# Forgetting-attention phase: score products computed from float32r high and low parts, with the casting and splitting spread over ScalarE and GpSimd

A Trainium2 kernel in raw Bass, reviewed for correctness before it was run.

## The reference

~~~python
import math
import jax, jax.numpy as jnp
from jax import lax
import numpy as np
D_MODEL = 1024
BATCH = 1
SEQ = 1024
DEPTH = 2
N_A = DEPTH // 2
N_B = DEPTH - N_A
HEAD_DIM = 64
N_MAIN_HEADS = 12
D_MAIN = N_MAIN_HEADS * HEAD_DIM
N_MEM_HEADS = 4
D_MEMH = N_MEM_HEADS * HEAD_DIM
D_MIX = D_MAIN + D_MEMH
MEM_LEN = 256
D_DECAY_LORA = 64
D_AAA_LORA = 64
D_GATE_LORA = 160
D_SHIFT = 3 * D_MAIN + D_DECAY_LORA + D_AAA_LORA + D_GATE_LORA
D_IN_A = D_SHIFT + D_MEMH
D_IN_B = 2 * D_MAIN + D_MEMH
D_KV = 2 * D_MAIN + N_MAIN_HEADS
D_FF = 256 * (-(-8 * D_MODEL // (3 * 256)))
BLOCK_Q = 128
RMS_EPS = 1e-6
GN_EPS = 64e-5
ATTN_SCALE = HEAD_DIM ** -0.5
NEG_INF = -1e30
kernel_name = "rwkv7_fox_yoco_memory_hybrid"
def rms_norm(x, g, eps=RMS_EPS):
    xf = x.astype(jnp.float32)
    y = xf * lax.rsqrt(jnp.mean(xf * xf, axis=-1, keepdims=True) + eps)
    return (y * g.astype(jnp.float32)).astype(x.dtype)
def token_shift(u):
    return jnp.pad(u[:, :-1], ((0, 0), (1, 0), (0, 0)))
def split_heads(u, n):
    return u.reshape(u.shape[:-1] + (n, HEAD_DIM))
def swiglu(h, w_gate_up, w_down):
    gu = h @ w_gate_up
    return (jax.nn.silu(gu[..., :D_FF]) * gu[..., D_FF:]) @ w_down
def memory_attention(q_cols, mem, mem_norm_g, w_mem_kv, q_gain, k_gain):
    bsz, t = q_cols.shape[:2]
    q = rms_norm(split_heads(q_cols, N_MEM_HEADS), q_gain)
    kv = rms_norm(mem, mem_norm_g) @ w_mem_kv
    k = rms_norm(split_heads(kv[..., :D_MEMH], N_MEM_HEADS), k_gain)
    v = split_heads(kv[..., D_MEMH:], N_MEM_HEADS)
    s = jnp.einsum('bthd,bmhd->bhtm', q, k).astype(jnp.float32) * ATTN_SCALE
    p = jax.nn.softmax(s, axis=-1).astype(v.dtype)
    o = jnp.einsum('bhtm,bmhd->bthd', p, v)
    return o.reshape(bsz, t, D_MEMH)
def rwkv7_time_mix(u, mu, w0, w_up, a0, a_up, g_up, k_k, k_a, r_k, lnx_g, lnx_b):
    bsz, t = u.shape[:2]
    f32 = jnp.float32
    us = u + (token_shift(u) - u) * mu
    o = 0
    r = us[..., o:o + D_MAIN]; o += D_MAIN
    k = us[..., o:o + D_MAIN]; o += D_MAIN
    v = us[..., o:o + D_MAIN]; o += D_MAIN
    wd = us[..., o:o + D_DECAY_LORA]; o += D_DECAY_LORA
    ad = us[..., o:o + D_AAA_LORA]; o += D_AAA_LORA
    gd = us[..., o:o + D_GATE_LORA]
    w_log = -jax.nn.softplus(-(w0 + jnp.tanh(wd) @ w_up)) - 0.5
    decay = jnp.exp(-jnp.exp(w_log.astype(f32)))
    a = jax.nn.sigmoid(a0 + ad @ a_up)
    g = jax.nn.sigmoid(gd) @ g_up
    kk = split_heads((k * k_k).astype(f32), N_MAIN_HEADS)
    kk = kk * lax.rsqrt(jnp.maximum(jnp.sum(kk * kk, -1, keepdims=True), 1e-24))
    k = k * (1 + (a - 1) * k_a)
    rh, wh, kh, vh, ah = (split_heads(z.astype(f32), N_MAIN_HEADS) for z in (r, decay, k, v, a))
    def step(state, inp):
        r_t, w_t, k_t, v_t, kk_t, a_t = inp
        sa = jnp.einsum('bhvk,bhk->bhv', state, -kk_t)
        state = (state * w_t[:, :, None, :]
                 + sa[..., None] * (kk_t * a_t)[:, :, None, :]
                 + v_t[..., None] * k_t[:, :, None, :])
        return state, jnp.einsum('bhvk,bhk->bhv', state, r_t)
    xs = tuple(jnp.moveaxis(z, 1, 0) for z in (rh, wh, kh, vh, kk, ah))
    s0 = jnp.zeros((bsz, N_MAIN_HEADS, HEAD_DIM, HEAD_DIM), f32)
    _, y = lax.scan(step, s0, xs)
    y = jnp.moveaxis(y, 0, 1)
    mean = jnp.mean(y, -1, keepdims=True)
    var = jnp.mean(jnp.square(y - mean), -1, keepdims=True)
    yn = ((y - mean) * lax.rsqrt(var + GN_EPS)).reshape(bsz, t, D_MAIN)
    yn = yn * lnx_g.astype(f32) + lnx_b.astype(f32)
    bonus = jnp.sum(rh * kh * r_k.astype(f32), -1, keepdims=True) * vh
    out = (yn + bonus.reshape(bsz, t, D_MAIN)) * g.astype(f32)
    return out.astype(u.dtype)
def shared_kv(h, kv_norm_g, w_kv, b_f, k_gain):
    kvf = rms_norm(h, kv_norm_g) @ w_kv
    k = rms_norm(split_heads(kvf[..., :D_MAIN], N_MAIN_HEADS), k_gain)
    v = split_heads(kvf[..., D_MAIN:2 * D_MAIN], N_MAIN_HEADS)
    log_f = jax.nn.log_sigmoid((kvf[..., 2 * D_MAIN:] + b_f).astype(jnp.float32))
    c = jnp.cumsum(log_f, axis=1)
    return k, v, c
def forgetting_attention(q, k, v, c):
    t = q.shape[1]
    c_h = jnp.transpose(c, (0, 2, 1))
    outs = []
    for blk in range(t // BLOCK_Q):
        q0 = blk * BLOCK_Q
        q1 = q0 + BLOCK_Q
        s = jnp.einsum('bqhd,bkhd->bhqk', q[:, q0:q1], k[:, :q1]).astype(jnp.float32) * ATTN_SCALE
        s = s + c_h[:, :, q0:q1, None] - c_h[:, :, None, :q1]
        causal = jnp.arange(q1)[None, :] <= (q0 + jnp.arange(BLOCK_Q))[:, None]
        s = jnp.where(causal, s, NEG_INF)
        p = jax.nn.softmax(s, axis=-1).astype(v.dtype)
        outs.append(jnp.einsum('bhqk,bkhd->bqhd', p, v[:, :q1]))
    return jnp.concatenate(outs, axis=1)
def setup_inputs(seed: int = 0) -> dict:
    key = jax.random.key(seed)
    ks = iter(jax.random.split(key, 40))
    f32 = jnp.float32
    def nrm(shape, scale):
        return jax.random.normal(next(ks), shape, f32) * scale
    def gain(shape):
        return 1.0 + nrm(shape, 0.02)
    d = D_MODEL
    return {
        "x": nrm((BATCH, SEQ, d), 1.0),
        "mem": nrm((BATCH, MEM_LEN, d), 1.0),
        "mix_norm": gain((DEPTH, d)),
        "w_out": nrm((DEPTH, D_MIX, d), 0.5 * D_MIX ** -0.5),
        "mem_norm": gain((DEPTH, d)),
        "w_mem_kv": nrm((DEPTH, d, 2 * D_MEMH), d ** -0.5),
        "mem_q_gain": gain((DEPTH, HEAD_DIM)),
        "mem_k_gain": gain((DEPTH, HEAD_DIM)),
        "ffn_norm": gain((DEPTH, d)),
        "w_gate_up": nrm((DEPTH, d, 2 * D_FF), d ** -0.5),
        "w_down": nrm((DEPTH, D_FF, d), 0.5 * D_FF ** -0.5),
        "a_w_in": nrm((N_A, d, D_IN_A), d ** -0.5),
        "a_mu": jax.random.uniform(next(ks), (N_A, D_SHIFT), f32),
        "a_w0": nrm((N_A, D_MAIN), 0.5),
        "a_w_up": nrm((N_A, D_DECAY_LORA, D_MAIN), 0.1),
        "a_a0": nrm((N_A, D_MAIN), 0.5),
        "a_a_up": nrm((N_A, D_AAA_LORA, D_MAIN), 0.5 * D_AAA_LORA ** -0.5),
        "a_g_up": nrm((N_A, D_GATE_LORA, D_MAIN), D_GATE_LORA ** -0.5),
        "a_k_k": 0.85 + nrm((N_A, D_MAIN), 0.05),
        "a_k_a": 1.0 + nrm((N_A, D_MAIN), 0.05),
        "a_r_k": nrm((N_A, N_MAIN_HEADS, HEAD_DIM), 0.1),
        "a_lnx_g": gain((N_A, D_MAIN)),
        "a_lnx_b": nrm((N_A, D_MAIN), 0.02),
        "kv_norm": gain((d,)),
        "w_kv": nrm((d, D_KV), d ** -0.5),
        "b_f": 2.0 + nrm((N_MAIN_HEADS,), 0.5),
        "k_gain": gain((HEAD_DIM,)),
        "b_w_in": nrm((N_B, d, D_IN_B), d ** -0.5),
        "b_q_gain": gain((N_B, HEAD_DIM)),
    }
def reference(x, mem, mix_norm, w_out, mem_norm, w_mem_kv, mem_q_gain, mem_k_gain,
              ffn_norm, w_gate_up, w_down, a_w_in, a_mu, a_w0, a_w_up, a_a0, a_a_up,
              a_g_up, a_k_k, a_k_a, a_r_k, a_lnx_g, a_lnx_b, kv_norm, w_kv, b_f, k_gain,
              b_w_in, b_q_gain):
    bsz, t = x.shape[:2]
    def merge_and_ffn(x, l, main_out, mem_cols):
        mem_out = memory_attention(mem_cols, mem, mem_norm[l], w_mem_kv[l], mem_q_gain[l], mem_k_gain[l])
        x = x + jnp.concatenate([main_out, mem_out], axis=-1) @ w_out[l]
        return x + swiglu(rms_norm(x, ffn_norm[l]), w_gate_up[l], w_down[l])
    for i in range(N_A):
        l = i
        u = rms_norm(x, mix_norm[l]) @ a_w_in[i]
        main = rwkv7_time_mix(u[..., :D_SHIFT], a_mu[i], a_w0[i], a_w_up[i], a_a0[i], a_a_up[i],
                              a_g_up[i], a_k_k[i], a_k_a[i], a_r_k[i], a_lnx_g[i], a_lnx_b[i])
        x = merge_and_ffn(x, l, main, u[..., D_SHIFT:])
    k_sh, v_sh, c_sh = shared_kv(x, kv_norm, w_kv, b_f, k_gain)
    for j in range(N_B):
        l = N_A + j
        u = rms_norm(x, mix_norm[l]) @ b_w_in[j]
        q = rms_norm(split_heads(u[..., :D_MAIN], N_MAIN_HEADS), b_q_gain[j])
        o = forgetting_attention(q, k_sh, v_sh, c_sh).reshape(bsz, t, D_MAIN)
        main = o * jax.nn.sigmoid(u[..., D_MAIN:2 * D_MAIN])
        x = merge_and_ffn(x, l, main, u[..., 2 * D_MAIN:])
    return x
_drawn_inputs = setup_inputs
def setup_inputs(seed=0):
    import zlib
    import numpy as np
    out = dict(_drawn_inputs(seed))
    spreads = {}
    factors = {'mix_norm': 5.516,
     'mem_norm': 27.988,
     'mem_q_gain': 27.265,
     'mem_k_gain': 28.731,
     'ffn_norm': 20.93,
     'a_k_k': 64.0,
     'a_k_a': 3.89,
     'a_lnx_g': 64.0,
     'a_lnx_b': 64.0,
     'kv_norm': 50.464,
     'k_gain': 155.452,
     'b_q_gain': 51.049,
     'a_w0': 2.811,
     'a_w_up': 3.545,
     'b_f': 9.479}
    for name, (base, spread) in spreads.items():
        noise = np.random.default_rng([zlib.crc32(name.encode()), seed]).standard_normal(out[name].shape)
        drawn = base * np.exp(spread * noise) if base else spread * noise
        out[name] = __import__('jax').numpy.asarray(drawn.astype(out[name].dtype))
    for name, factor in factors.items():
        out[name] = (out[name] * factor).astype(out[name].dtype)
    return out
~~~

## The kernel before

This version passed the check below.

Parts that the change does not touch are left out, as marked.

~~~python
from contextlib import ExitStack
from collections import namedtuple
import math
import numpy as np
import concourse.bass as bass
from concourse import mybir
ALU = mybir.AluOpType
ACT = mybir.ActivationFunctionType
F32 = mybir.dt.float32
F32R = mybir.dt.float32r
AX_X = mybir.AxisListType.X
P = 128
D = 1024
KT = D // P
T = 1024
TT = T // P
HALF = 512
M = 256
HD = 64
D_MAIN = 768
PAIRS = D_MAIN // P
MEM_PAIRS = 2
D_FF = 2816
FT = D_FF // P
COLUMNS = FT // 2
FINISHED = [2, 3, 0, 1]
VISITS = 14
D_SHIFT = 2592
C = 64
RMS_EPS = 1e-6
GN_EPS = 64e-5
DECAY = math.exp(-0.5)
SCALE = HD ** -0.5
RAW = 4
RING = 7
HK = KT // 2
PROJ_PAIRS = ([(("keys", c), ("vt", PAIRS + c)) for c in range(PAIRS)] + [(("head", 0), ("head", 1))]
              + [(("head", 2 + i), ("gate", PAIRS + i)) for i in range(2)] + [(("head", 12), ("head", 13))]
              + [(("head", 4 + i), ("gate", PAIRS + 2 + i)) for i in range(2)] + [(("gate", 10), ("gate", 11))])
LEVELS = 5
# ... lines 41 to 72 left out
class Program:
# ... lines 74 to 78 left out
    def sem(self, name):
        s = self.nc.alloc_semaphore(f"{self.phase}_{name}")
# ... lines 81 to 94 left out
    def phase_over(self):
# ... lines 96 to 101 left out
        for s in self.cleared:
            self.nc.release_semaphore(s)
# ... lines 104 to 111 left out
    def sb(self, ctx, name, shape, dt=F32, side="left"):
        return ctx.enter_context(self.nc.sbuf_tensor(name, shape, dt, side=side))
# ... lines 114 to 258 left out
    def cast_block(self, act, j):
# ... lines 260 to 265 left out
        if j >= RING:
            act.wait_ge(self.block_done, j - RING + 1)
        self.nc.scalar.activation(self.whi[:, j % RING, 0:unit.sizes[b], :], self.block_source(j), ACT.Copy).then_inc(self.w_cast, 1)
    def plain_gemm(self, pe, u, banks, operand, kind="fm", width=T, before_k=None):
        nc = self.nc
# ... lines 271 to 315 left out
    def build(self):
        nc, ctx = self.nc, self.ctx
        with ctx:
# ... lines 319 to 323 left out
            self.ps = ctx.enter_context(nc.psum_tensor("ps", [P, 8, HALF], F32))
            dram = lambda name, shape: nc.dram_tensor(name, shape, F32, kind="Internal").ap()
# ... lines 326 to 333 left out
            self.w_raw = [ctx.enter_context(nc.semaphore(f"w_raw{r}")) for r in range(RAW)]
            self.w_gain = ctx.enter_context(nc.semaphore("w_gain"))
            self.strip_kept = ctx.enter_context(nc.semaphore("strip_kept"))
            self.fox_first = ctx.enter_context(nc.semaphore("fox_first"))
            self.fox_rest = ctx.enter_context(nc.semaphore("fox_rest"))
            self.gates_kept = ctx.enter_context(nc.semaphore("gates_kept"))
            self.x_last = [ctx.enter_context(nc.semaphore(f"x_last{r}")) for r in range(2)]
            self.w_sum = ctx.enter_context(nc.semaphore("w_sum"))
            self.w_cast = ctx.enter_context(nc.semaphore("w_cast"))
            self.w_hi = ctx.enter_context(nc.semaphore("w_hi"))
            self.w_lo = ctx.enter_context(nc.semaphore("w_lo"))
            self.block_done = ctx.enter_context(nc.semaphore("block_done"))
            self.params_in = ctx.enter_context(nc.semaphore("params_in"))
            self.out_stored = ctx.enter_context(nc.semaphore("out_stored"))
# ... lines 348 to 380 left out
    def phase_load(self):
        nc, ins, ps = self.nc, self.ins, self.ps
        with ExitStack() as scope:
# ... lines 384 to 441 left out
            def _(act):
# ... lines 443 to 446 left out
                for t in range(1, TT + M // P, 2):
                    act.wait_ge(turned, t + 1)
                    nc.scalar.activation(turned_to(t),
                                                         ps[:, 2 * (t % 4):2 * (t % 4) + 2, :].rearrange("p b (k c) -> p (b k) c", c=P), ACT.Copy).then_inc(odd_out, 1)
            @block.vector
            def _(dve):
# ... lines 453 to 495 left out
    def norm_act(self, act, gain, sq):
        for k in range(KT):
            self.nc.scalar.activation(self.hh[:, k, :], self.X[:, k, :], ACT.Copy, scale=self.param(gain, k)).then_inc(self.h_hi, 1)
        for k in range(KT):
            if k >= 2:
                act.wait_ge(self.added, max(k - 2, 1))
            self.nc.scalar.activation(sq[:, k % 2, :], self.X[:, k, :], ACT.Square).then_inc(self.squared, 1)
        act.wait_ge(self.sums, 1)
# ... lines 504 to 529 left out
    def phase_in_a(self, scope, kept):
        plan, nc = self.a_plan, self.nc
        with ExitStack() as ctx:
# ... lines 533 to 541 left out
            self.first_pair = {name: nc.alloc_semaphore(f"first_{name}") for name in (
# ... lines 543 to 551 left out
    def norm_and_gemm(self, block, name, plan, work, gain):
# ... lines 553 to 591 left out
        if has_mem:
            mem_of = [[i for i, (kind, c) in enumerate(plan) if kind in ("memk", "memv") and c[0] == l] for l in range(2)]
            mem_prep = {3: 0, mem_of[0][-1] + 1: 1}
            MEM_SUM, MEM_SPREAD = 4, 7
# ... lines 596 to 619 left out
        def first_products(pe, i, k):
# ... lines 621 to 628 left out
            elif (i, k) == (n - 3, 3):
# ... lines 630 to 632 left out
                for j in range(2):
                    mmul(ps[:, 6 + j, :], self.X[0:HD, 6, 0:P], lora[0:HD, at_half(j)], start=True, stop=True).then_inc(f["z_mm"], 1)
            elif (i, k) in ((n - 3, 6), (n - 2, 4)):
                p = i - (n - 3)
                if p:
                    pe.wait_ge(f["kk_used"], 2)
                for j in range(2):
                    if not p:
                        pe.wait_ge(f["z_act"], j + 1)
                    mmul(ps[:, 6 + j, :], self.X[HD:P, 6, p * P:(p + 1) * P], lora[HD:P, at_half(j)], start=True, stop=True).then_inc(f["a_mm"], 1)
            elif (i, k) == (n - 2, 0):
                pe.wait_ge(f["kk_rn"], 1)
# ... lines 645 to 652 left out
            elif (i, k) == (n - 1, 0):
                pe.wait_ge(f["rk_done"], 1)
                for j in range(2):
                    pe.wait_ge(f["a_act"], j + 3)
                    mmul(ps[:, 6 + j, :], self.const("pairsum"), tmp[:, at_half(j)], start=True, stop=True).then_inc(f["rk_sum"], 1)
        def first_activations(act, i):
            activate = nc.scalar.activation
# ... lines 660 to 667 left out
            elif i == n - 4:
                for j in range(2):
                    act.wait_ge(f["z_mm"], j + 1)
                    activate(cum[:, at_half(j)], ps[:, 6 + j, :], ACT.Sigmoid, bias=self.param("a_w0", 0)).then_inc(f["z_act"], 1)
                act.wait_ge(mem_lo, 2)
                for j in range(2):
                    act.wait_ge(f["a_mm"], j + 1)
                    activate(a0[:, at_half(j)], ps[:, 6 + j, :], ACT.Sigmoid, bias=self.param("a_a0", 0)).then_inc(f["a_act"], 1)
            elif i == n - 3:
                act.wait_ge(f["cum_done"], 1)
# ... lines 678 to 683 left out
                activate(tmp, a0, ACT.Identity, scale=self.param("a_k_a", 0), bias=self.param("one_minus_k_a", 0)).then_inc(f["rate_done"], 1)
                activate(self.X[:, 6, D_MAIN:D_MAIN + 16], chunks(dec)[:, :, C - 1], ACT.Copy).then_inc(f["decay_kept"], 1)
                for j in range(2):
                    act.wait_ge(f["a_mm"], j + 3)
                    activate(rates[:, 1, at_half(j)], ps[:, 6 + j, :], ACT.Sigmoid, bias=self.param("a_a0", 1)).then_inc(f["a_act"], 1)
            elif i == n - 2:
                landed(act, 19)
# ... lines 691 to 693 left out
        def first_features(dve, link, i):
# ... lines 695 to 699 left out
            elif i == n - 4:
                dve.wait_ge(f["kk_sum"], 2)
                ts(small[:, 0:32], ps[:, 6, 0:32], 1e-24, None, ALU.max).then_inc(sums_least, 1)
                dve.wait_ge(f["z_act"], 2)
                dve.wait_ge(runs_set, 1)
# ... lines 705 to 762 left out
        def _(pool):
            for j in range(split_from, split_to):
                if has_mem and j == self.first_block(s0 + MEM_SUM + 5):
                    pool.wait_ge(mem_ms, 1)
                    nc.gpsimd.tensor_tensor(self.mem_small[:, 2, :], self.mem_small[:, 1, :], self.const("minus_half")[:, 0:2], ALU.pow).then_inc(mem_rn, 1)
                self.split_block(pool, j)
            if has_mem:
                pool.wait_ge(sums_least, 1)
                for p in range(2):
                    nc.gpsimd.tensor_tensor(small[:, 32 + 16 * p:48 + 16 * p], small[:, 16 * p:16 * p + 16], self.const("minus_half"), ALU.pow).then_inc(f["kk_rn"], 1)
        @block.scalar
        def _(act):
            link = self.linker(act, soft)
            self.norm_act(act, gain, sq)
            for i, (kind, c) in enumerate(plan[:taken]):
# ... lines 778 to 807 left out
                for v in turned_after(i):
                    act.wait_ge(v_turned, before(v, "vt") + 1)
                    if v >= 3:
                        act.wait_ge(stored[v % 3], 16 * (v // 3))
                    nc.scalar.activation(evac[:, v % 3, :], self.bank2(3), ACT.Copy).then_inc(act_formed, 1)
                if i in heads:
                    act.wait_ge(head_sums, j + 1)
# ... lines 815 to 946 left out
    def phase_project(self):
        nc, ps, X, st, bh, bl, tokens = self.nc, self.ps, self.X, self.st, self.bh, self.bl, self.tokens
        u0, end = self.first["proj"], self.first["out1"]
        N = len(PROJ_PAIRS)
# ... lines 951 to 974 left out
        with ExitStack() as ctx:
# ... lines 976 to 988 left out
            def _(sp):
# ... lines 990 to 999 left out
                def first_operands():
# ... lines 1001 to 1003 left out
                    for r in range(2):
                        for i in range(2):
                            sp.wait_ge(stored[r][i], 16 * len(range(r or 2, max(wanted) + 1, 2)))
                    q0, k0, v0, gate0, decay0 = self.fox_operands(0)
                    sp.wait_ge(self.block_done, first(N) + 1)
                    sp.dma_start(q0, self.u_dram[0]).then_inc(self.fox_first, 16)
                    sp.dma_start(k0, self.kv_dram[0]).then_inc(self.fox_first, 16)
                    sp.wait_ge(self.block_done, first(N) + 3)
                    sp.dma_start(decay0, self.c_dram[0:2, :].partition_broadcast(P)).then_inc(self.fox_rest, 16)
# ... lines 1013 to 1153 left out
            def _(dve):
# ... lines 1155 to 1210 left out
                for p in range(1, N + 1):
# ... lines 1212 to 1236 left out
                    if p == 3:
                        dve.wait_ge(f_part, 3)
                        dve.wait_ge(f_in, 3)
                        nc.vector.scalar_tensor_tensor(out=two(f_log), in0=two(f_log), scalar=0.0, in1=f_soft,
                                                       op0=ALU.min, op1=ALU.subtract).then_inc(f_in, 1)
                        dve.wait_ge(f_in, 4)
                        nc.vector.tensor_tensor_scan(f_log, f_ones, f_log, 0.0, ALU.mult, ALU.add).then_inc(f_out, 1)
# ... lines 1244 to 1338 left out
    def phase_rwkv(self):
        nc, ins, ps = self.nc, self.ins, self.ps
        STEPS = T // 256
        S = PAIRS * STEPS
        NC = T // C
        with ExitStack() as ctx:
# ... lines 1345 to 1368 left out
            MV, TA, TB, MRB, TK, TV, MRK = range(7)
# ... lines 1370 to 1699 left out
            def _(act):
                copy = lambda out, x: nc.scalar.activation(out, x, ACT.Copy)
                def decay_sigmoid(p, j):
                    act.wait_ge(z_mm, 2 * p + j + 1)
                    act.wait_ge(cum_free, p)
                    nc.scalar.activation(cum[:, at_half(j)], side(j, True), ACT.Sigmoid, bias=self.param("a_w0", p)).then_inc(z_act, 1)
                def rate_sigmoid(p, j):
                    act.wait_ge(piece_mm, 5 * STEPS * (p - 1))
                    act.wait_ge(a_mm, 2 * p + j + 1)
                    nc.scalar.activation(a[:, p % 2, at_half(j)], side(j, True), ACT.Sigmoid, bias=self.param("a_a0", p)).then_inc(a_act, 1)
                def kk_square(p):
                    act.wait_ge(k_in, 16 * p)
# ... lines 1712 to 1728 left out
                def gate_copy(p, j):
                    act.wait_ge(g_mm, 2 * p + j + 1)
                    if p >= 2:
                        act.wait_ge(pair_done, p - 1)
                    copy(g[:, p % 2, at_half(j)], side(j, True)).then_inc(g_act, 1)
                def group_square(p, j):
                    act.wait_ge(y_added, STEPS * p + (3, 4)[j])
                    act.wait_ge(kk_sum, min(p + 3, PAIRS))
                    at = slice((0, 3 * 2 * P)[j], (3 * 2 * P, T)[j])
                    nc.scalar.activation(sq[:, at], y[:, p % 2, at], ACT.Square).then_inc(gn_sq, 1)
# ... lines 1739 to 1788 left out
                def u_copy(s, l):
# ... lines 1790 to 1795 left out
                    elif r == 16 and 2 <= w <= PAIRS:
                        act.wait_ge(kk_rn, min(w + 1, PAIRS))
                        act.wait_ge(gn_rn, w - 2)
                        width += 16
# ... lines 1800 to 1805 left out
                act.wait_ge(strip_scaled, 1)
                nc.scalar.activation(y[:, 1, :], y[:, 0, :], ACT.Copy, scale=self.param("one_minus_mu", strip)).then_inc(strip_kept, 1)
                for s in range(S + 2):
                    for l in range(1, LEVELS + 1):
# ... lines 1810 to 1826 left out
            def _(pool):
                def roots(buffer, done):
                    nc.gpsimd.tensor_tensor(buffer[:, 1, :], buffer[:, 0, :], self.const("minus_half"), ALU.pow).then_inc(done, 1)
                link = self.linker(pool, pool_link)
                mask = lambda name, n: self.const(name).rearrange("p (a c) -> p a c", a=1).broadcast_to([P, n, C])
                def make_join(n, l):
                    if l == 1:
                        pool.wait_ge(piece_dve, 6 * n + 1)
                    if n:
                        pool.wait_ge(u_done, u_count[n - 1, l])
                    nc.gpsimd.tensor_tensor(join[:, l - 1], lab[:, n % 2], mask(f"join{l}", 4), ALU.mult).then_inc(join_done, 1)
                def make_x0(n):
                    pool.wait_ge(piece_dve, 6 * n + 3)
                    eight = xx[:, n % 3].rearrange("p m u c -> p (m u) c")
                    nc.gpsimd.tensor_tensor(eight, eight, mask("ident64", 8), ALU.add).then_inc(x0, 1)
                def kk_roots(p):
                    pool.wait_ge(u_copied, u_count[u_at(STEPS * (p - 1), 2)])
# ... lines 1844 to 1849 left out
                def group_bonus(p):
                    pool.wait_ge(gn_formed, 2 * p + 2)
                    yp = y[:, p % 2, :]
                    nc.gpsimd.tensor_tensor(yp, yp, bonus[:, p % 3, :], ALU.add).then_inc(gn_bonus, 1)
                def group_out(p):
                    pool.wait_ge(gn_bonus, p + 1)
# ... lines 1856 to 1860 left out
                    if p == 4:
                        pool.wait_ge(g_mm, 2 * PAIRS)
                    nc.gpsimd.tensor_tensor(self.X[:, p, :], y[:, p % 2, :], g[:, p % 2, :], ALU.mult).then_inc(pair_done, 1)
                make_join(0, 1)
                make_x0(0)
# ... lines 1866 to 1890 left out
            def _(dve):
                link = self.linker(dve, self.vector_link)
                tt, stt, ts = nc.vector.tensor_tensor, nc.vector.scalar_tensor_tensor, nc.vector.tensor_scalar
                def prepare(p, stage, j=0):
# ... lines 1895 to 1916 left out
                    elif stage == "bonus":
# ... lines 1918 to 1920 left out
                        if p >= 3:
                            dve.wait_ge(pair_done, p - 2)
                        tt(bonus[:, p % 3, at_half(j)], value(p)[:, at_half(j)], side(j, p >= 1), ALU.mult).then_inc(bonus_done, 1)
                    elif stage == "b":
                        dve.wait_ge(kk_used, 2 * p + 2)
# ... lines 1926 to 1933 left out
                def group_norm(p, stage, j=0):
# ... lines 1935 to 1938 left out
                    elif stage == "scale":
                        dve.wait_ge(gn_bc, 2 * p + j + 1)
                        tt(yp[:, at_half(j)], yp[:, at_half(j)], side(j, p < PAIRS - 1), ALU.mult).then_inc(gn_scaled, 1)
                    elif stage == "bonus":
                        dve.wait_ge(gn_formed, 2 * p + 2)
# ... lines 1944 to 1997 left out
                def tail(o, i):
                    p, q = o // STEPS, o % STEPS
                    four = lambda x: x.rearrange("p (t b) c -> p b t c", t=2)
                    if i == "gh":
# ... lines 2002 to 2004 left out
                        decay = kept(p)[:, 4 * q:4 * q + 4].rearrange("p (t b c) -> p b t c", t=2, c=1).broadcast_to([P, 2, 2, C])
                        tt(four(hmat[:]), pair_banks(4, 4 * C, 0), decay, ALU.mult).then_inc(gh_ready, 1)
                    elif i == "rbar":
                        dve.wait_ge(gh_done, o + 1)
# ... lines 2009 to 2051 left out
                            dve.wait_ge(x0, n + 1)
                            dve.wait_ge(xx_added, xx_count[x] - 1)
                            if level < LEVELS:
                                now = xx[:, n % 3].rearrange("p m u c -> p m (u c)")
                                tt(now, now, ps[:, 0:2, 0:4 * C], ALU.add).then_inc(xx_added, 1)
                            else:
                                now = xx[:, n % 3, 1].rearrange("p u c -> p (u c)")
                                tt(now, now, ps[:, 1, 0:4 * C], ALU.add).then_inc(xx_added, 1)
                        if o >= 0 and l == 2:
                            tail(o, "gh")
                            tail(o, "rbar")
                        if o >= 0 and l in (4, 5):
                            tail(o, {4: 1, 5: 3}[l])
                        if s + 1 < S and l == 3:
                            piece(s + 1, 3)
                        side_work(s, l)
                        if s + 1 < S and l in (1, 5):
                            piece(s + 1, {1: 2, 5: 4}[l])
                        if o >= 0 and l >= 3:
                            tail(o, {3: 0, 4: 2, 5: "y"}[l])
                group_norm(PAIRS - 1, "ms")
                for j in range(2):
                    group_norm(PAIRS - 1, "scale", j)
                group_norm(PAIRS - 1, "bonus")
                group_norm(PAIRS - 1, "out")
        self.phase_over()
    def spread(self, cols, slot, tiles=TT):
        nc, ps = self.nc, self.ps
        for t in range(tiles):
            for h in range(2):
                mm = nc.tensor.matmul(ps[h * HD:(h + 1) * HD, 2 * slot + t // 4, (t % 4) * P:(t % 4 + 1) * P],
                                      cols[:, 2 * t + h:2 * t + h + 1].broadcast_to([P, HD]), self.const("ident"), start=True, stop=True)
        return mm
    def fox_operands(self, b):
        flat = lambda x: x.rearrange("p a c -> p (a c)").bitcast(F32)
        bh = self.bh
        return (flat(bh[:, 3 * b, 0:2, :]), flat(bh[:, 3 * b, 2:4, :]), flat(bh[:, 3 * b + 1, 0:2, :]), flat(bh[:, 3 * b + 1, 2:4, :]),
                bh[:, 3 * b + 2, :, :].rearrange("p (h a) c -> p h (a c)", h=2).bitcast(F32))
    def phase_fox(self):
        nc, ps = self.nc, self.ps
        with ExitStack() as ctx:
            sb = lambda n, shape: self.sb(ctx, f"fox_{n}", shape)
            self.phase_begins("fox")
            sg = self.sem
            q, k, v, gate, decay = zip(*(self.fox_operands(b) for b in range(2)))
            v = [x.rearrange("p (a c) -> p a c", a=TT) for x in v]
            decay_masked = sb("decay_masked", [P, 2, 2, T])
            prob, prob_t = sb("prob", [P, 2, 2, T]), sb("prob_t", [P, 2, 2, TT, P])
            least = sb("least", [P, 2, 2, 2])
            total, share = sb("total", [P, 2, 8]), sb("share", [P, 2, 8])
            scale = sb("scale", [P, 2, HALF])
            qk_in, rest_in, masked, mem_in = sg("qk_in"), sg("rest_in"), sg("masked"), sg("mem_in")
            scored, lowest, exped = sg("scored"), sg("lowest"), sg("exped")
            turned_d, turned_a, copied_d, copied_a = sg("turned_d"), sg("turned_a"), sg("copied_d"), sg("copied_a")
            shared, spread, scaled, summed, stored = sg("shared"), sg("spread"), sg("scaled"), sg("summed"), sg("stored")
            block = ctx.enter_context(nc.Block())
            units = [(p, t) for p in range(PAIRS) for t in (7, 3, 6, 2, 5, 1, 4, 0)]
            N = len(units)
            hs = (slice(0, HD), slice(HD, P))
            wide = lambda n: units[n][1] >= 4
            turns = lambda n: sum(2 if wide(m) else 1 for m in range(n))
            def rest_wait(engine, p):
                engine.wait_ge(rest_in if p else self.fox_rest, 48 * max(p, 1))
            @block.sync
            def _(sp):
                for p in range(1, PAIRS):
                    b = p % 2
                    if p >= 2:
                        sp.wait_ge(stored, 2 * (p - 1))
                    if p == 2:
                        sp.wait_ge(self.gates_kept, 2 * 16)
                    sp.dma_start(q[b], self.u_dram[p]).then_inc(qk_in, 16)
                    sp.dma_start(k[b], self.kv_dram[p]).then_inc(qk_in, 16)
                    sp.dma_start(decay[b], self.c_dram[2 * p:2 * p + 2, :].partition_broadcast(P)).then_inc(rest_in, 16)
                    sp.dma_start(v[b].rearrange("p a c -> p (a c)"), self.kv_dram[6 + p]).then_inc(rest_in, 16)
                    sp.dma_start(gate[b], self.u_dram[6 + p]).then_inc(rest_in, 16)
                    if p == 1:
                        for s in self.late_loads:
                            self.load_strip(sp, s)
                    sp.wait_ge(qk_in, 32 * p)
                    sp.wait_ge(rest_in, 48 * p)
                self.fetch_mem(sp, 1, 12, mem_in)
                sp.wait_ge(mem_in, 3 * 16 * MEM_PAIRS)
            @block.gpsimd
            def _(pool):
                future = self.const("future")
                for p in range(PAIRS):
                    rest_wait(pool, p)
                    if p >= 2:
                        pool.wait_ge(lowest, 2 * TT * (p - 1))
                    for _, t in units[TT * p:TT * (p + 1)]:
                        at = slice(t * P, (t + 1) * P)
                        for h in range(2):
                            nc.gpsimd.tensor_tensor(decay_masked[:, p % 2, h, at], decay[p % 2][:, h, at], future, ALU.add).then_inc(masked, 1)
            @block.tensor
            def _(pe):
                mmul = nc.tensor.matmul
                def scores(n):
                    p, t = units[n]
                    b = p % 2
                    if n % TT == 0:
                        pe.wait_ge(qk_in if p else self.fox_first, 32 * max(p, 1))
                    nk = (t + 1) * P
                    pe.wait_ge(lowest, 2 * n)
                    for c in range(0, nk, HALF):
                        w = min(HALF, nk - c)
                        for h in range(2):
                            mm = mmul(ps[:, 2 * h + c // HALF, 0:w], q[b][hs[h], t * P:(t + 1) * P], k[b][hs[h], c:c + w], start=True, stop=True)
                    mm.then_inc(scored, 1)
                def values(n):
                    p, t = units[n]
                    b = p % 2
                    if n % TT == 0:
                        rest_wait(pe, p)
                    pe.wait_ge(copied_d, turns(n + 1))
                    pe.wait_ge(copied_a, turns(n + 1))
                    if n % 4 == 0:
                        pe.wait_ge(stored, n // 4)
                    for j in range(t + 1):
                        for h in range(2):
                            mm = mmul(ps[hs[h], 6, n % 4 * P:(n % 4 + 1) * P], v[b][:, j, hs[h]], prob_t[:, n % 2, h, j, :], start=(j == 0), stop=(j == t))
                    if n % 4 == 3:
                        mm.then_inc(summed, 1)
                def turn(n, h):
                    p, t = units[n]
                    pe.wait_ge(exped, 2 * n + h + 1)
                    if wide(n):
                        pe.wait_ge(copied_d, turns(n) + h)
                        for j in range(4):
                            mm = nc.tensor.transpose(ps[:, 4, j * P:(j + 1) * P], prob[:, n % 2, h, j * P:(j + 1) * P], self.const("ident"))
                        mm.then_inc(turned_d, 1)
                        pe.wait_ge(copied_a, turns(n) + h)
                        for j in range(4, t + 1):
                            mm = nc.tensor.transpose(ps[:, 5, (j - 4) * P:(j - 3) * P], prob[:, n % 2, h, j * P:(j + 1) * P], self.const("ident"))
                        mm.then_inc(turned_a, 1)
                    else:
                        if h == 0:
                            pe.wait_ge(copied_d, turns(n))
                        else:
                            pe.wait_ge(copied_a, turns(n))
                        for j in range(t + 1):
                            mm = nc.tensor.transpose(ps[:, 4 + h, j * P:(j + 1) * P], prob[:, n % 2, h, j * P:(j + 1) * P], self.const("ident"))
                        mm.then_inc((turned_d, turned_a)[h], 1)
                def spread_shares(g):
                    pe.wait_ge(shared, g + 1)
                    for u in range(8):
                        mm = mmul(ps[hs[u % 2], 7, u // 2 * P:(u // 2 + 1) * P], share[:, g % 2, u:u + 1].broadcast_to([P, HD]),
                                  self.const("ident"), start=True, stop=True)
                    mm.then_inc(spread, 1)
                for i in range(N + 2):
                    if i < N:
                        scores(i)
                    if 1 <= i <= N:
                        turn(i - 1, 0)
                    if i >= 2:
                        values(i - 2)
                    if 1 <= i <= N:
                        turn(i - 1, 1)
                        if i % 4 == 0:
                            spread_shares(i // 4 - 1)
            @block.scalar
            def _(act):
                flat = lambda x: x.rearrange("p a c -> p (a c)")
                def turned_copy(n, h):
                    t = units[n][1]
                    if h == 0 and n >= 2:
                        act.wait_ge(copied_a, turns(n - 1))
                    if wide(n):
                        act.wait_ge(turned_a, turns(n) + h + 1)
                        nc.scalar.activation(flat(prob_t[:, n % 2, h, 4:t + 1, :]), ps[:, 5, 0:(t - 3) * P], ACT.Copy).then_inc(copied_a, 1)
                    elif h == 1:
                        act.wait_ge(turned_a, turns(n) + 1)
                        nc.scalar.activation(flat(prob_t[:, n % 2, h, 0:t + 1, :]), ps[:, 5, 0:(t + 1) * P], ACT.Copy).then_inc(copied_a, 1)
                for i in range(N + 1):
                    for h in range(2):
                        if i >= 1:
                            turned_copy(i - 1, h)
                        if i < N:
                            n, nk = i, (units[i][1] + 1) * P
                            act.wait_ge(lowest, 2 * n + h + 1)
                            if n >= 8 and n % 4 == 0 and h == 0:
                                act.wait_ge(shared, n // 4 - 1)
                            u = 2 * (n % 4) + h
                            nc.scalar.activation(prob[:, n % 2, h, 0:nk], prob[:, n % 2, h, 0:nk], ACT.Exp, bias=least[:, n % 2, h, 1:2], scale=-1.0,
                                                 accum_out=total[:, n // 4 % 2, u:u + 1]).then_inc(exped, 1)
            @block.vector
            def _(dve):
                link = self.linker(dve, self.vector_link)
                flat = lambda x: x.rearrange("p a c -> p (a c)")
                for i in range(N + 3):
                    n = i - 2
                    if 0 <= n < N and n % 4 == 3:
                        p, t = units[n]
                        dve.wait_ge(spread, n // 4 + 1)
                        for m in range(4):
                            last = nc.vector.tensor_tensor(scale[:, n // 4 % 2, m * P:(m + 1) * P], ps[:, 7, m * P:(m + 1) * P],
                                                           gate[p % 2][:, units[n - 3 + m][1] * P:(units[n - 3 + m][1] + 1) * P], ALU.mult)
                        last.then_inc(scaled, 1)
                    n = i
                    if n < N:
                        p, t = units[n]
                        nk = (t + 1) * P
                        dve.wait_ge(masked, 2 * (n + 1))
                        dve.wait_ge(scored, n + 1)
                        if n >= 2:
                            dve.wait_ge(turned_d, turns(n - 1))
                            dve.wait_ge(turned_a, turns(n - 1))
                    for h in range(2):
                        if n < N:
                            s = self.bank2(h)
                            if t:
                                link(nc.vector.tensor_tensor_reduce(
                                    out=prob[:, n % 2, h, 0:nk - P], in0=s[:, 0:nk - P], in1=decay[p % 2][:, h, 0:nk - P], scale=1.0, scalar=3e38,
                                    op0=ALU.add, op1=ALU.min, accum_out=least[:, n % 2, h, 0:1]))
                            nc.vector.tensor_tensor_reduce(
                                out=prob[:, n % 2, h, nk - P:nk], in0=s[:, nk - P:nk], in1=decay_masked[:, p % 2, h, nk - P:nk], scale=1.0,
                                scalar=least[:, n % 2, h, 0:1] if t else 3e38, op0=ALU.add, op1=ALU.min,
                                accum_out=least[:, n % 2, h, 1:2]).then_inc(lowest, 1)
                        m = n - 1
                        if 0 <= m < N:
                            tm = units[m][1]
# ... lines 2273 to 2292 left out
    def phase_mem_attention(self, layer):
        nc, ps = self.nc, self.ps
        name = f"mem{layer}"
        with ExitStack() as ctx:
# ... lines 2297 to 2299 left out
            MT = M // P
# ... lines 2301 to 2312 left out
            N = len(units)
# ... lines 2314 to 2326 left out
            def _(pe):
                mmul = nc.tensor.matmul
                def score(n):
# ... lines 2330 to 2332 left out
                    for h in range(2):
                        mm = mmul(scores(n)[:, h, :], q[hs[h], p, t * P:(t + 1) * P], k[hs[h], p, :], start=True, stop=True)
                    mm.then_inc(scored, 1)
                def turn(n):
                    pe.wait_ge(exped, n + 1)
# ... lines 2338 to 2374 left out
            def _(act):
                for i in range(N + 2):
                    n = i
                    if n < N:
                        act.wait_ge(lowest, n + 1)
                        if n >= 3:
                            act.wait_ge(turned, n - 2)
# ... lines 2382 to 2388 left out
                    if i % 4 == 0 and i >= 4:
                        g = i // 4 - 1
                        act.wait_ge(spread, g + 1)
                        if g >= 2:
                            act.wait_ge(stored, g - 1)
                        nc.scalar.activation(scale[:, g % 2, :], shares, ACT.Copy).then_inc(scaled, 1)
                    if i % 2 == 0 and 2 <= i < 2 + 2 * PAIRS:
                        c = i // 2 - 1
                        nc.scalar.activation(self.hh[:, c, :], self.X[:, c, :], ACT.Copy).then_inc(self.h_hi, 1)
            @block.vector
            def _(dve):
                for i in range(N + 2):
                    n = i
                    if n < N:
                        dve.wait_ge(scored, n + 1)
                        if n >= 2:
                            dve.wait_ge(exped, n - 1)
                        nc.vector.tensor_reduce(least[:, n % 2, :], scores(n), AX_X, ALU.min).then_inc(lowest, 1)
                    n = i - 1
                    if 0 <= n < N and n % 4 == 3:
# ... lines 2409 to 2429 left out
    def phase_out_and_ffn(self, l, scope, kept_scope):
# ... lines 2431 to 2434 left out
        with ExitStack() as ctx:
# ... lines 2436 to 2460 left out
            def _(act):
                for k in range(PAIRS, KT):
                    nc.scalar.activation(self.hh[:, k, :], self.X[:, k, :], ACT.Copy).then_inc(self.h_hi, 1)
                for k in range(KT - 1):
                    act.wait_ge(self.psum_free, k + 1)
                    if k >= 2:
                        act.wait_ge(self.added, max(k - 2, 1))
                    nc.scalar.activation(sq[:, k % 2, :], self.X[:, k, :], ACT.Square).then_inc(self.squared, 1)
                    act.wait_ge(kept[k], 16)
# ... lines 2470 to 2494 left out
    def phase_ffn(self, l, acc, scope, kept_scope):
# ... lines 2496 to 2502 left out
        with ExitStack() as ctx:
# ... lines 2504 to 2625 left out
            def _(pool):
# ... lines 2627 to 2630 left out
                def add_square(n):
                    pool.wait_ge(self.squared, n + 3)
                    if n > 1:
                        pool.wait_ge(self.added, n)
                    nc.gpsimd.tensor_tensor(acc, acc, staged(1), ALU.add).then_inc(self.added, 1)
                for j in range(split_from, split_to):
                    self.split_block(pool, j)
# ... lines 2638 to 2648 left out
            def _(act):
# ... lines 2650 to 2667 left out
                for k in range(KT):
                    if k == 2:
                        nc.scalar.activation(staged(1), X[:, KT - 1, :], ACT.Square).then_inc(self.squared, 1)
                    if k == KT - 1:
                        act.wait_ge(self.strip_kept, 16 * (l + 1))
                        act.wait_ge(self.squared, 1)
                        nc.scalar.activation(X[:, k, :], X[:, k, :], ACT.Copy, scale=self.param(f"ffn_norm{l}", k)).then_inc(self.squared, 1)
                        act.wait_ge(self.squared, 2)
                    copy(blocks_of(bh, k), two(X[:, k, :])).then_inc(self.h_hi, 1)
# ... lines 2677 to 3039 left out
    def phase_store(self):
        nc, ps = self.nc, self.ps
        with ExitStack() as ctx:
# ... lines 3043 to 3063 left out
            def _(act):
                for t in range(1, TT, 2):
                    act.wait_ge(turned, t + 1)
                    nc.scalar.activation(xo[:, t, :], self.bank2(t % 4), ACT.Copy).then_inc(odd_out, 1)
            @block.sync
            def _(sp):
# ... lines 3070 to 3073 left out
_INS = ["x", "mem", "mix_norm", "w_out", "mem_norm", "w_mem_kv", "mem_q_gain", "mem_k_gain", "ffn_norm", "w_gate_up", "w_down",
        "a_w_in", "a_mu", "a_w0", "a_w_up", "a_a0", "a_a_up", "a_g_up", "a_k_k", "a_k_a", "a_r_k", "a_lnx_g", "a_lnx_b",
        "kv_norm", "w_kv", "b_f", "k_gain", "b_w_in", "b_q_gain"]
def kernel(**inputs):
# ... lines 3078 to 3082 left out
    for name, a in [(n, inputs[n]) for n in _INS] + [("consts", consts)]:
        a = np.ascontiguousarray(a)
        arrays[f"in_{name}"] = a
        aps[name] = nc.dram_tensor(f"in_{name}", a.shape, F32, kind="ExternalInput").ap()
    out = nc.dram_tensor("out_x", (1, T, D), F32, kind="ExternalOutput").ap()
# ... lines 3088 to 3093 left out
~~~

## The change

The change replaces the plain float32 score matmuls of the forgetting attention with three float32r products: high·high, high·low and low·high. ScalarE rounds each query tile and each half of the keys to a high part. GpSimd then subtracts that part from the original in place, so the loaded buffer becomes the low part. Query casts run two units ahead, key casts run half a pair ahead, and masking runs four units ahead, so TensorE should rarely wait. Narrow score tiles are widened to 256 columns to keep the float32r matmul at its efficient width.

~~~diff
--- before.py
+++ after.py
@@ -2093,8 +2093,13 @@
             sb = lambda n, shape: self.sb(ctx, f"fox_{n}", shape)
             self.phase_begins("fox")
             sg = self.sem
             q, k, v, gate, decay = zip(*(self.fox_operands(b) for b in range(2)))
+            q_low, k_low = ([x.bitcast(F32R) for x in y] for y in (q, k))
+            k_high = [self.sb(ctx, f"fox_k_high{b}", [P, T], F32R) for b in range(2)]
+            q_high = self.sb(ctx, "fox_q_high", [P, 2, P], F32R)
+            q_cast, k_cast, q_split, k_split = sg("q_cast"), sg("k_cast"), sg("q_split"), sg("k_split")
+            at_half = lambda j: slice(j * HALF, (j + 1) * HALF)
             v = [x.rearrange("p (a c) -> p a c", a=TT) for x in v]
             decay_masked = sb("decay_masked", [P, 2, 2, T])
             prob, prob_t = sb("prob", [P, 2, 2, T]), sb("prob_t", [P, 2, 2, TT, P])
             least = sb("least", [P, 2, 2, 2])
@@ -2134,30 +2139,57 @@
                 sp.wait_ge(mem_in, 3 * 16 * MEM_PAIRS)
             @block.gpsimd
             def _(pool):
                 future = self.const("future")
-                for p in range(PAIRS):
-                    rest_wait(pool, p)
-                    if p >= 2:
-                        pool.wait_ge(lowest, 2 * TT * (p - 1))
-                    for _, t in units[TT * p:TT * (p + 1)]:
-                        at = slice(t * P, (t + 1) * P)
-                        for h in range(2):
-                            nc.gpsimd.tensor_tensor(decay_masked[:, p % 2, h, at], decay[p % 2][:, h, at], future, ALU.add).then_inc(masked, 1)
+                def mask(n):
+                    p, t = units[n]
+                    at = slice(t * P, (t + 1) * P)
+                    if n % TT == 0:
+                        rest_wait(pool, p)
+                        if p >= 2:
+                            pool.wait_ge(lowest, 2 * TT * (p - 1))
+                    for h in range(2):
+                        nc.gpsimd.tensor_tensor(decay_masked[:, p % 2, h, at], decay[p % 2][:, h, at], future, ALU.add).then_inc(masked, 1)
+                def split_q(n):
+                    p, t = units[n]
+                    at = slice(t * P, (t + 1) * P)
+                    pool.wait_ge(q_cast, n + 1)
+                    nc.gpsimd.tensor_tensor(q_low[p % 2][:, at], q[p % 2][:, at], q_high[:, n % 2, :].bitcast(F32), ALU.subtract).then_inc(q_split, 1)
+                def split_k(p, j):
+                    at = at_half(j)
+                    pool.wait_ge(k_cast, 2 * p + j + 1)
+                    nc.gpsimd.tensor_tensor(k_low[p % 2][:, at], k[p % 2][:, at], k_high[p % 2][:, at].bitcast(F32), ALU.subtract).then_inc(k_split, 1)
+                split_q(0)
+                split_k(0, 0)
+                split_k(0, 1)
+                split_q(1)
+                for n in range(4):
+                    mask(n)
+                for n in range(N):
+                    if n + 2 < N:
+                        split_q(n + 2)
+                    if n % TT in (4, 5) and n // TT + 1 < PAIRS:
+                        split_k(n // TT + 1, n % TT - 4)
+                    if n + 4 < N:
+                        mask(n + 4)
             @block.tensor
             def _(pe):
                 mmul = nc.tensor.matmul
                 def scores(n):
                     p, t = units[n]
                     b = p % 2
-                    if n % TT == 0:
-                        pe.wait_ge(qk_in if p else self.fox_first, 32 * max(p, 1))
                     nk = (t + 1) * P
                     pe.wait_ge(lowest, 2 * n)
+                    pe.wait_ge(q_split, n + 1)
+                    q_parts = (q_high[:, n % 2, :], q_low[b][:, t * P:(t + 1) * P])
                     for c in range(0, nk, HALF):
-                        w = min(HALF, nk - c)
-                        for h in range(2):
-                            mm = mmul(ps[:, 2 * h + c // HALF, 0:w], q[b][hs[h], t * P:(t + 1) * P], k[b][hs[h], c:c + w], start=True, stop=True)
+                        w = min(HALF, max(nk - c, 2 * P))
+                        if n % TT == 0:
+                            pe.wait_ge(k_split, 2 * p + c // HALF + 1)
+                        for n_part, (x, y) in enumerate(((q_parts[0], k_high[b]), (q_parts[0], k_low[b]), (q_parts[1], k_high[b]))):
+                            for h in range(2):
+                                mm = mmul(ps[:, 2 * h + c // HALF, 0:w], x[hs[h], :], y[hs[h], c:c + w], start=(n_part == 0), stop=(n_part == 2),
+                                          skip_group_check=True)
                     mm.then_inc(scored, 1)
                 def values(n):
                     p, t = units[n]
                     b = p % 2
@@ -2221,10 +2253,29 @@
                         nc.scalar.activation(flat(prob_t[:, n % 2, h, 4:t + 1, :]), ps[:, 5, 0:(t - 3) * P], ACT.Copy).then_inc(copied_a, 1)
                     elif h == 1:
                         act.wait_ge(turned_a, turns(n) + 1)
                         nc.scalar.activation(flat(prob_t[:, n % 2, h, 0:t + 1, :]), ps[:, 5, 0:(t + 1) * P], ACT.Copy).then_inc(copied_a, 1)
+                def cast_k(p, j):
+                    if j == 0:
+                        act.wait_ge(qk_in if p else self.fox_first, 32 * max(p, 1))
+                    nc.scalar.activation(k_high[p % 2][:, at_half(j)], k[p % 2][:, at_half(j)], ACT.Copy).then_inc(k_cast, 1)
+                def cast_q(n):
+                    p, t = units[n]
+                    if n >= 2:
+                        act.wait_ge(scored, n - 1)
+                        act.wait_ge(q_split, n - 1)
+                    nc.scalar.activation(q_high[:, n % 2, :], q[p % 2][:, t * P:(t + 1) * P], ACT.Copy).then_inc(q_cast, 1)
+                act.wait_ge(self.fox_first, 32)
+                cast_q(0)
+                cast_k(0, 0)
+                cast_k(0, 1)
+                cast_q(1)
                 for i in range(N + 1):
+                    if i < N and i % TT in (4, 5) and i // TT + 1 < PAIRS:
+                        cast_k(i // TT + 1, i % TT - 4)
                     for h in range(2):
+                        if h == 1 and i + 2 < N:
+                            cast_q(i + 2)
                         if i >= 1:
                             turned_copy(i - 1, h)
                         if i < N:
                             n, nk = i, (units[i][1] + 1) * P
~~~

## The check

The check is the build for the chip, then a run in the instruction-level simulator with its race detector on. The run must end, and the outputs must be finite and agree with the reference within bounds. The ways it can end:

A. it passes
B. a data race: two accesses to the same memory (SBUF, PSUM or DRAM) that nothing orders, a PSUM bank conflict among them
C. a semaphore race: a wait that different increments can meet, or an increment or clear that is not ordered with a wait and can change what the wait sees
D. deadlock or hang: instructions wait on each other for ever, whether the build finds the cycle, the simulator stops, or the run times out
E. NaN or inf turns up in an output or on the way
F. wrong values: finite, but they differ from the reference by more than the check allows
G. a read of memory that was never written or still holds another tile's data, or an access out of bounds
H. the build refuses the kernel: no space, an operand or instruction that the hardware rules do not allow, or a check of the builder such as low-precision accumulation
I. the chip stops the program with an error

## The review, before the run

There are 48 units, eight per pair, and t runs 7,3,6,2,5,1,4,0 within a pair. The risks below are taken in order.

**New buffers against SBUF room.** `k_high` adds 2 × 4 KiB and `q_high` adds 1 KiB per partition. The visible fox locals (`decay_masked`, `prob`, `prob_t`, `scale`) already take about 52 KiB. The persistent allocations are in omitted lines, so about 9 KiB of free space cannot be proved. The economy of the design (lows in place, `q_high` only two tiles) suggests the budget was known. The later fox buffers also move by 9 KiB, so a DMA outliving the project phase could matter. `gates_kept` is such a DMA, and its source is not shown.

**`q_high`, slot n % 2.** ScalarE writes it; GpSimd and TensorE read it. Before reuse, `cast_q(n)` waits for `scored >= n-1` and `q_split >= n-1`. These are exactly the TensorE and GpSimd reads of unit n-2. Safe.

**In-place `q_low`.** `split_q(n)` waits for `q_cast >= n+1`, and `scores(n)` waits for `q_split >= n+1`. Each unit touches its own 128-column slice, so `cast_q` two units ahead reads other columns. Each slice is split once per pair.

**`k_high` and `k_low`.** `k_cast` and `k_split` reach 2p+j+1 in order. At t=7 both column halves are used, so TensorE waits for 2p+1 and then 2p+2, and later units inherit this. `cast_k(p+1, 0)` runs at i = 8p+4 and overwrites the high part of pair p-1. ScalarE has by then waited for `lowest` through unit 8p+3, so TensorE has finished pair p-1. Safe.

**Loads.** ScalarE now waits for `qk_in` or `fox_first`; GpSimd and TensorE inherit this through the cast and split semaphores. `cast_q(8p)` runs at i = 8p-2, after `cast_k(p, 0)` at i = 8p-4 has waited for 32p. Reloading a buffer waits for `stored >= 2*(p-1)`, which follows every use by pair p-2.

**Deadlock.**
- `scores(n)` needs `split_q(n)` from GpSimd trip n-2 and `cast_q(n)` from ScalarE trip n-2. That cast needs `scored` for unit n-2 and earlier exponentials.
- VectorE at unit n needs `mask(n)`, issued in GpSimd trip n-4 after `split_q(n-2)`.
- The tightest point is `cast_k(p+1, 0)` at i = 8p+4. Its load needs pair p-1 stored. VectorE's loop runs only to N+3, so that store comes no later than VectorE trip 8p+2, which needs no later ScalarE trip.
- `mask(8p)` waits for `rest_in` at GpSimd trip 8p-4, and the same argument covers it. No cycle found.
- At the start, four masks and two query splits precede the loop, enough for units 0 and 1. `cast_q(2)` then needs `scored >= 1`, `q_split >= 1` and, ahead of it on ScalarE, the first exponential of unit 0.

**Masking.** The order of n is unchanged, so `masked >= 2*(n+1)` still counts two per unit. The guard `lowest >= 2*TT*(p-1)` still protects `decay_masked[p % 2]`.

**PSUM.** Head h writes only banks 2h and 2h+1, so the two row tiles never share a bank. Interleaved groups sit in different banks, so one group's start cannot clear another's written bits, the hazard in the Trainium skill's "PSUM — Partial Sum Buffer". `lowest >= 2n` orders reuse after both VectorE reads. The final matmul carries `scored`.

**Widened tiles.** At t=0, w is 256 and keys 128–255 are read. At t=4, c=512, keys 512–767 are read. All are loaded and split, and VectorE still reads only 0:nk.

**Numerics and dtypes.** The cast-and-subtract pattern follows `cast_block`/`split_block`. The residual should fit the low part, and only low·low is dropped. With large `k_gain` and `b_q_gain`, scores have a spread near 8000. A relative error around 2^-22 gives about 2e-3, which softmax tolerates. Both matmul operands are float32r and last written by instructions with float32r outputs.

**Semaphores.** Each new one has a single incrementing engine, and its final value is awaited by another engine.

The place that deserves the least trust is the extra SBUF allocation ahead of `decay_masked`, because the total is not visible. Next is the early `cast_k`, which leaves the load only about two units of slack. That is a stall, not a fault.

Chances: A 72%, B 5%, C 2%, D 4%, E 1%, F 5%, G 2%, H 8%, I 1%.

Forecast: A.

## The result

The version passed the check. It also gave the right result on a Trainium2 chip.

## Which parts matter

Each of these was run through the same check:

- the change without its part at lines 2138 to 2145 (from `for p in range(PAIRS):`) of the kernel before: deadlocked ("DeadlockException: Deadlock detected! / simulate(): machine quiescent with 15 timeline(s) still parked — deadlock: /   core 0 I-23985: parked on SemWait { wait: SyncWait { sync_type: semaphore, id: 120, ant_name: Some("fox_stored"), wait_mode: sem_ge_imm, wait_value: Some(2), wait_reg: None }, receive_overhead_ns: 0 }")
- the change without its part at lines 2152 to 2159 (from `if n % TT == 0:`) of the kernel before: failed with a data race ("RaceCondition: Single-core race (core 0) / WRITE(b_hi0) without proper synchronization with prior op READ(b_hi0) which is PE instruction #11876, but this WRITE is only synchronized with PE instructions through #11873. / Prior Instruction I-24258 :  PE Matmult out=[dt.float32@ps_set+512:[[4096, 128], [1, 512]]] in=[dt.float32@b_hi0_set+1536:[[14336, 64], [1, 512]], dt.float32@b_hi0_set+896:[[14336, 64], [1, 128]]] start_tensor_calc=True stop_tensor_calc=True tile_size=(64, 128) tile_position=(0, 0) ")
- the change without its part at lines 2225 to 2227 (from `for i in range(N + 1):`) of the kernel before: deadlocked ("DeadlockException: Deadlock detected! / simulate(): machine quiescent with 29 timeline(s) still parked — deadlock: /   core 0 I-23985: parked on SemWait { wait: SyncWait { sync_type: semaphore, id: 120, ant_name: Some("fox_stored"), wait_mode: sem_ge_imm, wait_value: Some(2), wait_reg: None }, receive_overhead_ns: 0 }")

## Why

The change adds a pipeline ahead of each score matmul: ScalarE casts, GpSimd subtracts in place, and TensorE multiplies. The check passed, and the chip run gave the right result. The riskiest places hold as follows.

**In-place low parts.** `split_q` and `split_k` overwrite the loaded `q[b]` and `k[b]` through `q_low` and `k_low`. Four waits order this. GpSimd waits `pool.wait_ge(q_cast, n + 1)` or `pool.wait_ge(k_cast, 2 * p + j + 1)`. TensorE waits `pe.wait_ge(q_split, n + 1)`, and at a pair's first unit `pe.wait_ge(k_split, 2 * p + c // HALF + 1)`.

The run with the old TensorE part shows what these waits carry. There TensorE reads `q[b]` and `k[b]` after waiting for the load and `lowest` but for no split, and the detector reports a write of `b_hi0` unordered with a matmul read. That matmul reads offset 896 = 7 × 128 for q, so t = 7. It reads offset 1536 = 1024 + 512 for k, so c = 512, and its output at `ps_set+512` is bank 1, so h = 0. The message does not name the writer. In the printed phase, the writes to this buffer that the change adds are the in-place subtractions.

**Every stage feeds the next.** Without the ScalarE part, `q_cast` never rises. GpSimd's first step is `split_q(0)`, ahead of its first mask, so it parks at `q_cast >= 1`. TensorE's first unit then parks at `q_split >= 1`. With the old GpSimd loop the masks of pairs 0 and 1 are made but `q_split` never rises, so TensorE parks at the same wait.

In both runs nothing is scored or stored. SyncE passes p = 1, which has no `stored` wait, and at p = 2 needs `stored >= 2*(p-1) = 2`. The tool prints `fox_stored` with wait value 2, which fits that line. It is the end of the chain, not its cause.

**`q_high` reuse.** `cast_q(n)` waits `scored >= n-1` and `q_split >= n-1`, which covers both readers of unit n-2 in slot n % 2. A cast one unit earlier, with those waits loosened to match and no third slot, could overwrite a tile that unit n-2 still reads (not run).

**`k_high` reuse.** `cast_k(p+1, 0)` runs in ScalarE trip 8p+4. Trip 8p+3 has already waited for `lowest` of unit 8p+3, which follows all scores of pair p-1.

**Loads.** TensorE's own wait for the query and key loads is gone; `cast_k(p, 0)` holds it. Its count of 32 per pair is sound because SyncE executes `sp.wait_ge(qk_in, 32 * p)` before the next pair's loads. For p >= 1 the first query cast of pair p is in trip 8p-2, after that wait in trip 8p-4.

**Start and look-ahead.** Two query splits, two key splits and four masks precede the GpSimd loop. The key wait of pair p+1 sits at trip 8p+4. For p >= 1 its load needs pair p-1 stored, which needs no later ScalarE or GpSimd trip.

**PSUM.** Heads use banks 2h + c // HALF, so no bank holds two open groups. `start=(n_part == 0)` is set once per group; setting it on every part would lose the earlier products (not run). The widened tiles (t = 0 and t = 4) read loaded, split keys, and VectorE still reads only `0:nk`.

The evidence leaves some points open. No run isolates the dropped low·low product, the 256-column widening or the individual `q_high` guards. The pass shows only that they sufficed here. The free SBUF room is not printed; the build shows that it was enough.

## On a chip

A simulator pass does not by itself show that silicon rounds float32r operands as the simulator does; nothing shown compares the two. The Trainium skill's "PSUM — Partial Sum Buffer" says that two row tiles writing one bank and quadrant at the same time collide on the chip, and the code avoids this by giving each head its own banks. The stated chip run returned the right result, which shows, for that run only, that neither point spoiled the output.

## The review in hindsight

The forecast was right. The deciding steps were the waits matched stage by stage: "`split_q(n)` waits for `q_cast >= n+1`, and `scores(n)` waits for `q_split >= n+1`", and the count placing `cast_k(p+1, 0)` behind all scores of pair p-1. The runs with a part left out confirm that the chain is load-bearing: without the casts or the splits it deadlocks, and without TensorE's new part, its waits and its products together, it races.

There are two small flaws. The numeric argument uses "A relative error around 2^-22" without deriving it from any printed line, so the estimate of 2e-3 rests on an assumption that no run isolates. The loads paragraph also counts `qk_in` at 32 per pair without citing `sp.wait_ge(qk_in, 32 * p)`, the line that stops the next pair's DMAs from filling that count.

The doubt about SBUF room was fair, since the persistent allocations are among the lines left out; the build settled it.

## What to carry to other kernels

When a buffer is rewritten in place before its consumer reads it, make the consumer wait for the rewrite, not for the load: with the old TensorE part, which waits for the load and for no split, the run here raced. When a new producer stage is put into a pipeline, follow each new semaphore from its first increment to its first wait, because removing either stage here stalled every engine behind it. The wait that a deadlock report prints may be the far end of the chain, so walk back from each wait to the instruction that should meet it, until one is found that is missing or cannot run. For a DMA semaphore shared by several loads, look for the line that keeps later loads from filling an earlier count.
